# A change to a kernel

A Trainium2 kernel in raw Bass. Each change is traced through the code before it is run; then its result is given, and at the end why.

## The inputs

From the reference program:

~~~python
D_MODEL = 1024
BATCH = 1
SEQ = 1024
DEPTH = 2
DEC_BATCH = 1
DEC_SEQ = 256
PAST_LEN = 128
N_MIXERS = 2
N_CONV_LAYERS = (DEPTH + 1) // 2
N_ATTN_LAYERS = DEPTH // 2
CONV_WIDTH = 31
N_HEADS = 16
HEAD_DIM = D_MODEL // N_HEADS
N_KV_HEADS = 4
GROUP = N_HEADS // N_KV_HEADS
WINDOW = 128
BLOCK = 128
D_FF = 2752
FFN_CONV_WIDTH = 3
LN_EPS = 1e-5
NEG_BIG = -1e30
DEEPNORM_ALPHA = (2.0 * DEPTH) ** 0.25
DEEPNORM_BETA = (8.0 * DEPTH) ** -0.25
kernel_name = "hybrid_conformer_swa_convffn_encoder"
_drawn_inputs = setup_inputs
def setup_inputs(seed: int = 0) -> dict:
    key = jax.random.key(seed)
    ks = jax.random.split(key, 32)
    D, F, KVD = D_MODEL, D_FF, N_KV_HEADS * HEAD_DIM
    nA, nB = N_CONV_LAYERS, N_ATTN_LAYERS
    def nrm(k, shape, scale):
        return jax.random.normal(k, shape, jnp.float32) * scale
    def gain(k, shape):
        return 1.0 + nrm(k, shape, 0.02)
    beta = DEEPNORM_BETA
    w_k = nrm(ks[10], (nB, D, KVD), D ** -0.5)
    w_v = nrm(ks[11], (nB, D, KVD), D ** -0.5 * beta)
    return {
        "x_prompt": nrm(ks[0], (BATCH, SEQ, D), 1.0),
        "x_sample": nrm(ks[1], (DEC_BATCH, DEC_SEQ, D), 1.0),
        "conv_w_pw1": nrm(ks[2], (nA, D, 2 * D), D ** -0.5),
        "conv_b_pw1": nrm(ks[3], (nA, 2 * D), 0.02),
        "conv_w_dw": nrm(ks[4], (nA, CONV_WIDTH, D), CONV_WIDTH ** -0.5),
        "conv_b_dw": nrm(ks[5], (nA, D), 0.02),
        "conv_norm_g": gain(ks[6], (nA, D)),
        "conv_norm_b": nrm(ks[7], (nA, D), 0.02),
        "conv_w_pw2": nrm(ks[8], (nA, D, D), D ** -0.5 * beta),
        "conv_b_pw2": nrm(ks[9], (nA, D), 0.02),
        "attn_w_q": nrm(ks[12], (nB, D, N_HEADS * HEAD_DIM), D ** -0.5),
        "attn_w_kv": jnp.concatenate([w_k, w_v], axis=-1),
        "attn_w_o": nrm(ks[13], (nB, N_HEADS * HEAD_DIM, D), D ** -0.5 * beta),
        "attn_sink": nrm(ks[14], (nB, N_HEADS), 0.5),
        "ffn_w_up": nrm(ks[15], (DEPTH, D, 2 * F), D ** -0.5),
        "ffn_w_dw": nrm(ks[16], (DEPTH, FFN_CONV_WIDTH, 2 * F), FFN_CONV_WIDTH ** -0.5),
        "ffn_b_dw": nrm(ks[17], (DEPTH, 2 * F), 0.02),
        "ffn_w_down": nrm(ks[18], (DEPTH, F, D), F ** -0.5 * beta),
        "ln_mix_g": gain(ks[19], (DEPTH, D)),
        "ln_mix_b": nrm(ks[20], (DEPTH, D), 0.02),
        "ln_ffn_g": gain(ks[21], (DEPTH, D)),
        "ln_ffn_b": nrm(ks[22], (DEPTH, D), 0.02),
    }
def setup_inputs(seed=0):
    import zlib
    import numpy as np
    out = dict(_drawn_inputs(seed))
    spreads = {}
    factors = {'conv_b_pw1': 8.0,
     'conv_b_dw': 6.591,
     'conv_norm_g': 22.647,
     'conv_norm_b': 24.206,
     'conv_b_pw2': 21.607,
     'attn_sink': 8.0,
     'ffn_b_dw': 6.666}
    for name, (base, spread) in spreads.items():
        noise = np.random.default_rng([zlib.crc32(name.encode()), seed]).standard_normal(out[name].shape)
        drawn = base * np.exp(spread * noise) if base else spread * noise
        out[name] = __import__('jax').numpy.asarray(drawn.astype(out[name].dtype))
    for name, factor in factors.items():
        out[name] = (out[name] * factor).astype(out[name].dtype)
    return out
~~~

## The kernel

This version passes the check below. Parts that the changes do not touch are left out, as marked.

~~~python
from contextlib import ExitStack
import concourse.bass as bass
from concourse import mybir
F32 = mybir.dt.float32
F32R = mybir.dt.float32r
I32 = mybir.dt.int32
ALU = mybir.AluOpType
ACT = mybir.ActivationFunctionType
AX_X = mybir.AxisListType.X
P = 128
HALF = 512
RAW = 4
RING = 8
class Count:
# ... lines 15 to 18 left out
    def one(self):
        self.n += 1
        return 1
# ... lines 22 to 25 left out
        before = self.n
# ... lines 27 to 31 left out
def trunk(nc, w, out_prompt, out_sample, residual_dram):
    D = w["x_prompt"].shape[2]
    S0, S1 = w["x_prompt"].shape[1], w["x_sample"].shape[1]
    T = S0 + S1
    TT = T // P
    KT = D // P
# ... lines 38 to 56 left out
    CHUNKS = [(0, HALF), (HALF, HALF), (S0, S1)]
# ... lines 58 to 85 left out
    with ExitStack() as ctx:
        def sb(name, shape, dt=F32, where=ctx):
            return where.enter_context(nc.sbuf_tensor(name, shape, dt))
# ... lines 89 to 122 left out
        ident = sb("ident", [P, P])
# ... lines 124 to 138 left out
        stats = sb("stats", [P, 2, 2, 6])
# ... lines 140 to 157 left out
        with ExitStack() as a:
            normed = sb("conv_normed", [P, TT, D], where=a)
# ... lines 160 to 180 left out
        conv = y[:].rearrange("p t d -> p (t d)").rearrange("p (k t) -> p k t", k=KT)
        act_out = [y[:, t0:t1, :].rearrange("p b d -> p (b d)").rearrange("p (k t) -> p k t", k=KT)
                   for t0, t1 in ((0, 4), (4, 8), (8, TT))]
        q_sb = conv
        bank = [ctx.enter_context(nc.psum_tensor(f"bank{i}", [P, HALF], F32)) for i in range(8)]
# ... lines 186 to 196 left out
        vec_step = sem("vec_step")
# ... lines 198 to 210 left out
        conv_done = sem("conv_done")
        ct_turned = sem("conv_tile_turned")
        ct_kept = sem("conv_tile_kept")
# ... lines 214 to 219 left out
        conv_var = sem("conv_variances_ready")
# ... lines 221 to 281 left out
        def cols(t):
            return slice(t * P, (t + 1) * P)
# ... lines 284 to 339 left out
        def probs_T_slot(i, j, par):
# ... lines 341 to 345 left out
            return q_sb[:, GROUP * par:GROUP * (par + 1), cols(TT - 4 + pair)]
# ... lines 347 to 367 left out
        def cell(c):
            j = c % 4
            if c < 8:
                return c // 2, c % 2, [A11, A12][c % 2], slice(0, QUARTER), cols(c // 2)
            if c < 28:
                tile, half, block_of = {2: (j, 0, S2), 3: (j, 0, S3), 4: (j + 4, 0, S1X), 5: (j, 1, S4),
                                        6: (j + 4, 1, A22)}[c // 4]
                return tile, half, block_of, slice(0, QUARTER), cols(j)
            return T0 + j // 2, j % 2, SMP, slice(QUARTER * (j % 2), QUARTER * (j % 2 + 1)), cols(j // 2)
# ... lines 377 to 381 left out
        def _(sp):
# ... lines 383 to 429 left out
            for n in range(2):
                for k in range(KT):
                    row_piece(B_PW2 + n * KT + k, w["conv_w_pw2"][0, cols(k), n * HALF:(n + 1) * HALF])
            def ffn_pieces(layer):
# ... lines 434 to 440 left out
                for g, (t0, t1) in enumerate(D_GROUPS):
                    for f in range(H_STEPS):
                        r, i = base + RAWS_UP + 2 * (H_STEPS * g + f), H_STEPS * g + f
                        if f < FT:
                            for n in range(2):
                                row_piece(r + n, down[cols(f), n * HALF:(n + 1) * HALF])
# ... lines 447 to 463 left out
                        if layer == 1 and g >= 1 and f in OUT_STORES:
                            k = OUT_STORES.index(f)
# ... lines 466 to 499 left out
        EARLY = 4
# ... lines 501 to 510 left out
        TILES_TO = [(c0 + n) // P for c0, n in CHUNKS]
        def last_diag(j):
            where = slice(None), j // TILES_TO[0], cols(j % TILES_TO[0])
# ... lines 514 to 516 left out
        assert (LAST_PAIRS - 1) // TILES_TO[0] < LAST_ROW
# ... lines 518 to 535 left out
        TAIL_ORDER_V = steps("add 0, add 1, add 2, add 3, stats 7, add 4, norm 7, stats 8, add 5, norm 8, stats 9, "
                             "low 7, norm 9, low 8, low 9")
        @block.gpsimd
        def _(pool):
            step = Count()
            pool.memset(ident[:], 0.0).then_inc(pool_step, step.one())
            pool.wait_ge(pool_step, step.now())
            pool.affine_select(out=ident[:], in_=ident[:], compare_op=ALU.not_equal, fill=1.0, base=0,
                               pattern=[[-1, P]], channel_multiplier=1).then_inc(consts_ready, 1)
            pool.memset(eps[:, 0:1], EPS).then_inc(pool_step, step.one())
# ... lines 546 to 557 left out
            pool.iota(dist_i[:], pattern=[[-1, 3 * P]], base=P, channel_multiplier=1).then_inc(pool_step, step.one())
            pool.wait_ge(pool_step, step.now())
            pool.tensor_copy(dist[:], dist_i[:]).then_inc(pool_step, step.one())
            pool.wait_ge(pool_step, step.now())
            pool.affine_select(out=dist[:], in_=dist[:], compare_op=ALU.is_ge, fill=FAR, base=0,
                               pattern=[[1, 3 * P]], channel_multiplier=-1).then_inc(pool_step, step.one())
# ... lines 564 to 587 left out
            def low(p, source):
                pool.wait_ge(piece_hi, p + 1)
                pool.tensor_tensor(WL[:, ring(p), :], source, WH[:, ring(p), :].bitcast(F32), ALU.subtract
# ... lines 591 to 615 left out
            def ffn(layer):
# ... lines 617 to 641 left out
                for i in range(H_ALL):
# ... lines 643 to 645 left out
                    if layer == 1 and g >= 1 and f - 4 in LN_AT:
                        before = D_GROUPS[g - 1]
                        t = before[0] + LN_AT.index(f - 4)
# ... lines 649 to 668 left out
        def _(pe):
# ... lines 670 to 687 left out
            def turn_tile(use, t):
# ... lines 689 to 691 left out
                for half in range(2):
                    if before:
                        pe.wait_ge(turned_lo, 2 * (TT * use + before[-1]) + half + 1)
                    for j in range(4):
                        mm = pe.transpose(bank[TURN_BANK[use][t] + half][:, cols(j)],
                                          y[:, t, cols(4 * half + j)], ident[:])
                    mm.then_inc(turned, 1)
            def turn_cell(layer, c):
# ... lines 700 to 709 left out
                for j in range(4):
                    mm = pe.transpose(bank[CELL_BANK[c]][:, cols(j)], y[:, tile, cols(4 * half + j)], ident[:])
# ... lines 712 to 716 left out
            for t in range(TILES_TO[0]):
                turn_x(t)
            def turn_tables():
                pe.wait_ge(consts_ready, 3)
                pe.wait_ge(tables_landed, 16 * N_TABLE_DMAS)
                pe.wait_ge(turned_lo, 2 * TILES_TO[1])
                for layer in range(DEPTH):
                    for tap in range(4):
                        o = (4 * layer + tap) * CONV_COLS
                        mm = pe.transpose(bank[6][:, o:o + CONV_COLS], ffn_rows[:, layer, tap, :],
                                          ident[0:CONV_COLS, 0:CONV_COLS])
                mm.then_inc(tab_turned, 1)
                for k in range(KT):
                    mm = pe.transpose(bank[7][:, k * TAPS:(k + 1) * TAPS], conv_rows[:, cols(k)],
                                      ident[0:TAPS, 0:TAPS])
                mm.then_inc(tab_turned, 1)
                n = 5 * KT
                pe.transpose(bank[7][:, KT * TAPS:KT * TAPS + n], chan_rows[:, :], ident[0:n, 0:n]
                             ).then_inc(tab_turned, 1)
            def back_first():
                pe.wait_ge(cn_ready, 4)
                pe.wait_ge(ct_kept, TT)
                for k in range(KT):
                    for t in range(4):
                        mm = pe.transpose(bank[k][:, cols(t)], normed[:, t, cols(k)], ident[:])
                    mm.then_inc(cn_turned, 1)
            def back_second(k):
                pe.wait_ge(cn_ready, 8)
                pe.wait_ge(silu_ready, k + 5)
                for t in range(4):
                    mm = pe.transpose(bank[4 + k % 4][:, cols(t)], normed[:, 4 + t, cols(k)], ident[:])
                mm.then_inc(cn_turned, 1)
            def back_third(m):
                pe.wait_ge(cn_ready, TT)
                pe.wait_ge(proj_kept, m + 1)
                for k in (2 * m, 2 * m + 1):
                    for t in range(2):
                        mm = pe.transpose(bank[m][:, cols(2 * (k % 2) + t)], normed[:, 8 + t, cols(k)], ident[:])
# ... lines 755 to 761 left out
                    for k in range(KT):
                        between.get(KT * (q > p) + k, lambda: None)()
                        mm = product(bank[b][:, 0:n], wblock(q, k), xpart(k, c0, n),
                                     k == 0, k == KT - 1, uses=last_chunk and k % 4 == 3)
                return mm
            def tap_pair(b, diagonals, hi, lo, at, n, first, last, done):
                for m, (left, right) in enumerate(((0, hi), (0, lo), (1, hi))):
                    for h, rows in enumerate(HALVES):
                        mm = pe.matmul(bank[b + h][:, 0:n], diagonals[left][rows], right[rows, at:at + n],
                                       start=(first and m == 0), stop=(last and m == 2))
                        if owed[0]:
                            mm.then_inc(piece_used, 1)
                            owed[0] = False
                        if last and m == 2:
                            mm.then_inc(done, 1)
            def conv_taps(c, i, first, ch):
                if ch == 0:
                    pe.wait_ge(diag_ready, i * 2 + c + 1)
                    pe.wait_ge(glu_lo_ready, i * 2 + c + 1)
                if not first or c or ch:
                    pe.wait_ge(acc_ready, i * 24 + 12 * c + 4 * ch)
                c0, n = tap_chunks(TAP_PAIRS)[ch]
                for j in range(TAP_PAIRS):
                    tap_pair(6, (diag[:, 0, j, :], diag[:, 1, j, :]), glu_hi, glu_lo, c0 + V_TAPS + j, n,
                             j == 0, j == TAP_PAIRS - 1, taps_done)
            def last_taps():
                pe.wait_ge(diag_ready, KT)
                pe.wait_ge(glu_lo_ready, KT)
                pe.wait_ge(glu_done, 3 * KT)
                for ch in range(3):
                    if ch != 1:
                        pe.wait_ge(acc_ready, 12 * (KT - 1) + 2 * ch)
                    c0, n = tap_chunks(LAST_PAIRS)[ch]
                    for j in range(LAST_PAIRS):
                        m = min(n, ROW - c0) if j == LAST_PAIRS - 1 else n
                        tap_pair(LAST_BANKS[ch], last_diag(j), last_glu[0], last_glu[1], c0 + j, m,
                                 j == 0, j == LAST_PAIRS - 1, taps_done)
            def pw1_round(i, first):
                for c in range(2):
                    for ch, (c0, n) in enumerate(CHUNKS):
                        s = 3 * c + ch
                        if first and c == 0:
                            pe.wait_ge(turned_lo, 2 * TILES_TO[ch])
                        if ch == 0:
                            pe.wait_ge(piece_split, i * 8 + 4 * c + 2)
                        if not first or s >= 3:
                            pe.wait_ge(glu_done, i * 6 + s - 2)
                        turns = [range(TILES_TO[0], TILES_TO[1]), range(TILES_TO[1], TT)]
                        between = {}
                        if first and c == 0 and ch < 2:
                            between = {4 * (t % 4) + 2: (lambda t=t: turn_x(t)) for t in turns[ch]}
                            if ch == 1:
                                between[12] = turn_tables
                        if ch == 0:
                            between[KT] = lambda c=c: pe.wait_ge(piece_split, i * 8 + 4 * c + 4)
                        pair_chunk(B_PW1 + 4 * c, 2 * ch, 2 * ch + 1, c0, n, ch == 2, between
                                   ).then_inc(pw1_done, 1)
                        if c == 1:
                            conv_taps(0, i, first, ch)
                        elif not first:
                            conv_taps(1, i - 1, False, ch)
# ... lines 823 to 829 stand in the diff
                    turn_conv(t, k)
            pe.wait_ge(conv_done, KT)
# ... lines 832 to 840 stand in the diff
            def projection_bank(use, n, t):
                if n == 0:
                    if t >= 8:
                        pe.wait_ge(proj_kept, N_PROJ * use + t - 7)
                    return bank[t % 8]
                pe.wait_ge(proj_kept, N_PROJ * use + (t + 3 if t < 4 else TT + t - 3))
                return bank[2 + t % 4]
            def project(base, use, n, k, t):
                p = base + n * KT + k
                out = projection_bank(use, n, t) if k == 0 else bank[t % 8 if n == 0 else 2 + t % 4]
                pe.wait_ge(piece_split, p + 1)
                mm = product(out[:, :], xpart(k, t * P, P), (WH[:, ring(p), :], WL[:, ring(p), :]),
                             k == 0, k == KT - 1, uses=(t == TT - 1))
                if k == KT - 1:
                    mm.then_inc(proj_done, 1)
            def out_projection(base, use):
                for t0, t1 in BLOCKS:
                    if use == 1 and t0 > 0:
                        pe.wait_ge(av_lo, len(ATT))
                    b = BLOCKS.index((t0, t1))
                    for k in range(KT):
                        if use == 0:
                            pe.wait_ge(silu_lo, KT * b + k + 1)
                        for t in range(t0, t1):
                            if use == 0 and k == 0:
                                pe.wait_ge(silu_ready, (t + 1, t + 9, 2 * (t - 8) + 18)[b])
                            project(base, use, 0, k, t)
                        if use == 0:
                            back_between(b, k)
                for t in range(TT - 2):
                    for k in range(KT):
                        project(base, use, 1, k, t)
                    if 2 <= t < 6:
                        if t == 2:
                            pe.wait_ge(proj_kept, N_PROJ * use + TT)
                        turn_cell(use, 2 * (t - 2))
                        turn_cell(use, 2 * (t - 2) + 1)
                for k in range(KT):
                    for t in range(TT - 2, TT):
                        project(base, use, 1, k, t)
            back_first()
            out_projection(B_PW2, 0)
            def ffn(layer):
                base = FFN_BASE[layer]
                x0, y0, w0, s0 = UPS_X * layer, UPS_Y * layer, UPS_W * layer, UPS_S * layer
                kept0, summed0, cells0 = KEPT_ALL * layer, SUMMED_ALL * layer, CELLS * layer
                tiles0 = FT * layer
                def block(out, p, x, start, stop, uses=0, between={}, k0=0, more=False):
                    for k in range(QUARTER):
                        between.get(k, lambda: None)()
                        mm = product(out, wblock(p, k), (x[0][:, k0 + k, :], x[1][:, k0 + k, :]),
                                     start and k == 0, stop and k == QUARTER - 1, uses=uses and k == QUARTER - 1,
                                     more=more)
                    between.get(QUARTER, lambda: None)()
                    return mm
                def cells(first):
                    return {k: (lambda c=c: turn_cell(layer, c))
                            for k, c in zip((1, 2, 3, 4), range(first, first + 4))}
                def sections(f):
                    p = base + ROLES * f
                    X, Y, W, Sg = bank[f % 2][:], bank[4][:], bank[5][:], bank[6][:, 0:S1]
# ... lines 902 to 987 left out
                def down_bank_free(g, u):
                    if g > 0:
                        b = D_BANKS[g][u]
                        pe.wait_ge(down_kept, N_DOWN * layer + D_FIRST[g - 1] + D_BANKS[g - 1].index(b) + 1)
# ... lines 992 to 1005 left out
                def down_step(g, f):
# ... lines 1007 to 1010 left out
                    for n in range(2):
# ... lines 1012 to 1014 left out
                        for t in range(t1 - t0):
# ... lines 1016 to 1019 left out
                            if f < FT:
                                mm = product(out, (hi[:, cols(t)], lo[:, cols(t)]), weights, f == 0, False, uses=last)
                            else:
                                mm = pe.matmul(out, hi[:, cols(t)], weights[0], start=False, stop=False)
# ... lines 1024 to 1026 left out
                                pe.matmul(out, hi[:, cols(t)], weights[1], start=False, stop=True
# ... lines 1028 to 1033 left out
                for g in range(3):
                    for f in range(H_STEPS):
                        if layer == 0 and g >= 1 and f - 1 in LN_AT:
                            t = D_GROUPS[g - 1][0] + LN_AT.index(f - 1)
# ... lines 1038 to 1067 left out
            for bank_used in (2, 3):
                pe.wait_ge(down_kept, down_last + D_BANKS[2].index(bank_used) + 1)
            for what, j in END_ORDER:
                if what == "turn":
                    turn_tile(1, j)
                else:
                    pe.wait_ge(turned_lo, 2 * (TT + (TILES_TO[j[1]] if what == "k" else j + 1)))
# ... lines 1075 to 1078 left out
            def scores(i, heads):
# ... lines 1080 to 1083 left out
                for s in heads:
# ... lines 1085 to 1088 left out
                    pe.matmul(bank[SCORE_BANKS[q % 3]][:, 0:len(kb) * P], q_sb[half, GROUP * rr + s // 2, cols(n)],
                              k_sb[half, rr, kb[0] * P:(kb[-1] + 1) * P], start=True, stop=True
                              ).then_inc(score_done, 1)
            def turn_probs(i, j):
# ... lines 1093 to 1096 left out
                for par in range(2):
# ... lines 1098 to 1102 left out
                    for r in range(GROUP):
                        mm = pe.transpose(bank[PROBS_BANKS[u % 3]][:, cols(r)],
                                          probs_of(i)[:, 2 * r + par, c0:c0 + P], ident[:])
# ... lines 1106 to 1146 left out
        def _(act):
# ... lines 1148 to 1164 left out
            def x_high(use, t):
                for half in range(2):
                    act.wait_ge(turned, 2 * (TT * use + t) + half + 1)
                    act.activation(XH[:, 4 * half:4 * half + 4, cols(t)],
                                   bank[TURN_BANK[use][t] + half][:].rearrange("p (k t) -> p k t", t=P), ACT.Copy
# ... lines 1170 to 1183 left out
            def diagonals(c, i):
                act.sem_inc(act_passed, 1)
                for part, table in enumerate((tap_hi[:].bitcast(F32), tap_lo[:])):
                    for j in range(TAP_PAIRS):
                        for half, out in enumerate(HALVES):
                            ins = act.activation(diag[:, part, j, out], ident_half[:], ACT.Copy,
                                                 scale=table[:, bass.ds(i * 2 + c, 1), half, j])
                ins.then_inc(diag_ready, 1)
            def keep_own(c, i, b, ch, shift):
                src, dst = own_columns(ch, shift)
                for h, rows in enumerate(HALVES):
                    act.activation(conv[rows, bass.ds(i * 2 + c, 1), dst], bank[b + h][rows, src], ACT.Identity,
                                   bias=chan[rows, 0, bass.ds(i * 2 + c, 1)]).then_inc(acc_ready, 1)
            def keep_moved(b, ch, shift):
                src, dst = moved_columns(ch, shift)
                for h, rows in enumerate(HALVES):
                    act.activation(moved[rows, dst], bank[b + h][MOVED_FROM[h], src], ACT.Copy
                                   ).then_inc(acc_ready, 1)
            def keep_taps(c, i, first, ch):
                act.wait_ge(taps_done, i * 12 + 6 * c + 2 * ch + 2)
                if ch == 0 and not first:
                    act.wait_ge(moved_added, i * 2 + c)
                act.sem_inc(act_passed, 1)
                keep_own(c, i, 6, ch, TAP_PAIRS)
                keep_moved(6, ch, TAP_PAIRS)
            def last_diagonals(part, first, end):
                table = (last_hi[:].bitcast(F32), last_lo[:])[part]
                for j in range(first, end):
                    for half, out in enumerate(HALVES):
                        ins = act.activation(last_diag(j)[part][:, out], ident_half[:], ACT.Copy,
                                             scale=table[:, half, j:j + 1])
                if part == 1 and end == LAST_PAIRS:
                    ins.then_inc(diag_ready, 1)
            def keep_last_taps():
                act.wait_ge(moved_added, KT - 1)
                for ch in range(3):
                    act.wait_ge(taps_done, 6 * (KT - 1) + 2 * ch + 2)
                    act.sem_inc(act_passed, 1)
                    keep_own(1, KT // 2 - 1, LAST_BANKS[ch], ch, LAST_PAIRS)
                    keep_moved(LAST_BANKS[ch], ch, LAST_PAIRS)
            def gate_high(c, i, out):
                act.wait_ge(glu_done, i * 6 + 3 * c + 3)
                act.activation(out, glu[:, c, :], ACT.Copy).then_inc(glu_hi_ready, 1)
            def pw1_round(i, first, last=False):
                for c in range(2):
                    for ch, (c0, n) in enumerate(CHUNKS):
                        s = 3 * c + ch
                        act.wait_ge(pw1_done, i * 6 + s + 1)
                        act.sem_inc(act_passed, 1)
                        act.activation(conv[:, bass.ds(i * 2 + c, 1), c0:c0 + n], bank[2 * ch + 1][:, 0:n],
                                       ACT.Sigmoid, bias=chan[:, 4, bass.ds(i * 2 + c, 1)]
                                       ).then_inc(sig_ready, 1)
                        if last and c == 1 and ch == 1:
                            last_diagonals(1, 0, LAST_PAIRS // 2)
                        if last and c == 1 and ch == 2:
                            gate_high(c, i, last_glu[0])
                        if c == 1:
                            keep_taps(0, i, first, ch)
                        elif not first:
                            keep_taps(1, i - 1, False, ch)
                        if last and c == 1 and ch == 0:
                            last_diagonals(0, 0, LAST_PAIRS)
                        if last and c == 1 and ch == 1:
                            last_diagonals(1, LAST_PAIRS // 2, LAST_PAIRS)
                    if last and c == 1:
                        keep_last_taps()
                    else:
                        gate_high(c, i, glu_hi[:])
                        diagonals(c, i)
            pw1_round(0, True)
            pw1_round(1, False)
            with act.Fori(2, KT // 2 - 1) as i:
                pw1_round(i, False)
            pw1_round(KT // 2 - 1, False, last=True)
            def conv_deviation(t0, t1):
                act.wait_ge(conv_var, t1)
                act.activation(std[:, t0:t1], mv[:, t0:t1, 1], ACT.Sqrt, bias=eps[:, 0:1]).then_inc(conv_std, 1)
            for t in range(TT):
# ... lines 1262 to 1270 stand in the diff
                act.wait_ge(cn_turned, (k + 1, KT + k + 1, 2 * KT + k // 2 + 1)[b])
                act.activation(act_out[b][:, k, :], source, ACT.Silu, bias=chan[:, 2, k:k + 1],
                               scale=chan[:, 1, k:k + 1]).then_inc(silu_ready, 1)
            def silu_high(b, k):
                c0, n = CHUNKS[b]
                act.wait_ge(silu_ready, KT * b + k + 1)
                act.activation(XH[:, k, c0:c0 + n], act_out[b][:, k, :], ACT.Copy).then_inc(silu_hi, 1)
            def load_residual(b):
                act.wait_ge(silu_lo, KT * (b + 1))
                for t in range(*BLOCKS[b]):
                    act.dma_start(y[:, t, :], x_rows[t]).then_inc(res_landed[t], 16)
            silu(0, 0)
            silu_high(0, 0)
            silu(0, 1)
            silu(0, 2)
            silu(0, 3)
            for k in range(4, KT):
                silu_high(0, k - 3)
                silu(0, k)
            for k in range(KT - 3, KT):
                silu_high(0, k)
            act.dma_start(pw2_bias[:], w["conv_b_pw2"][0:1, :].to_broadcast([P, D])).then_inc(bias_landed, 16)
            conv_deviation(EARLY, TT)
            for k in range(KT):
                silu(1, k)
                silu_high(1, k)
                if k == 3:
                    load_residual(0)
            load_residual(1)
            for k in range(KT):
                silu(2, k)
                silu_high(2, k)
            load_residual(2)
            load_gains(0)
            def ffn(layer):
                base, r0, mix, use = FFN_BASE[layer], RAW_BASE[layer], 2 * layer, 2 * layer + 1
                x0, y0, w0, s0 = UPS_X * layer, UPS_Y * layer, UPS_W * layer, UPS_S * layer
                tiles0 = (FT + 1) * layer
                stored = RES_FFN + 2 * layer
                def keep_residual(t):
                    act.wait_ge(ln_ready, TT * mix + t + 1)
                    store_residual(t)
                def cell_high(c):
                    _, _, into, k, at = cell(c)
                    act.wait_ge(cell_turned, CELLS * layer + c + 1)
                    if c == 24:
                        act.wait_ge(ln_ready, TT * (mix + 1))
                    act.activation(into[0][:, k, at], bank[CELL_BANK[c]][:].rearrange("p (k t) -> p k t", t=P),
                                   ACT.Copy).then_inc(cell_hi, 1)
                def cells_high(first):
                    for c in range(first, first + 4):
                        cell_high(c)
                def high(p, source):
                    act.wait_ge(piece_used, base + p - RING + 1)
                    act.activation(WH[:, ring(base + p), :], source, ACT.Copy).then_inc(piece_hi, 1)
                def role_high(f, j):
                    r = r0 + 4 * f
                    if j in (0, 1, 2, 7):
                        of = r + min(j, 3)
                        act.wait_ge(raw_landed[of % RAW], landed(of))
# ... lines 1331 to 1339 left out
                def h_part(i):
# ... lines 1341 to 1346 left out
                    act.activation(hi[0:rows, 0:n], landed_raw[0:rows, 0:n], ACT.Copy).then_inc(h_high, 1)
# ... lines 1348 to 1361 left out
                def centre(out, source, f, part):
                    act.activation(out, source, ACT.Identity, scale=tab(1, part, f), bias=tab(3, part, f)
                                   ).then_inc(ffn_mid, 1)
                def keep(out, source):
                    act.activation(out, source, ACT.Copy).then_inc(up_kept, 1)
# ... lines 1367 to 1498 left out
                for i in range(H_RING, H_ALL):
                    g, f = divmod(i, H_STEPS)
                    before = D_GROUPS[g - 1] if g else (0, 0)
                    def tile_at(step):
                        k = LN_AT.index(step) if step in LN_AT else TT
# ... lines 1504 to 1523 left out
            def scale_out(t):
                act.wait_ge(out_gained, t + 1)
                act.wait_ge(inverse_ready, t + 1)
                act.activation(y[:, t, :], y[:, t, :], ACT.Copy, scale=rstd[:, t:t + 1]).then_inc(out_normed, 1)
            ffn(0)
            unit = 0
            def keep(out, n, scale=1.0):
                nonlocal unit
                act.wait_ge(qkv_done, unit + 1)
                act.activation(out, bank[2 + unit % 2][:, 0:n], ACT.Copy, scale=scale).then_inc(qkv_kept, 1)
# ... lines 1534 to 1547 left out
            def set_sink(i):
                rr = ATT[i][1]
                act.activation(probs_of(i)[:, :, 3 * P].rearrange("p (r s) -> p r s", s=2),
                               sink[:, HEADS * rr:HEADS * (rr + 1)].rearrange("p (s r) -> p r s", s=2),
                               ACT.Copy, scale=-1.0).then_inc(sink_set, 1)
# ... lines 1553 to 1563 left out
            def keep_turned(i, j):
                for par in range(2):
# ... lines 1566 to 1569 left out
                    act.activation(probs_T_slot(i, j, par),
                                   bank[PROBS_BANKS[u % 3]][:].rearrange("p (r t) -> p r t", t=P), ACT.Copy
# ... lines 1572 to 1605 left out
        def _(dve):
            vs = Count()
            def norm_stats(ln, t, written):
                dve.wait_ge(*written)
                for half in range(2):
                    dve.bn_stats(stats[:, t % 2, half, :], y[:, t, half * HALF:(half + 1) * HALF]
                                 ).then_inc(vec_step, vs.one())
                dve.wait_ge(vec_step, vs.now())
                dve.bn_aggr(mv[:, t, :], stats[:, t % 2, :, :]).then_inc(var_ready, 1)
            def norm_apply(ln, t, between=lambda: None):
# ... lines 1616 to 1622 left out
                dve.scalar_tensor_tensor(out=tile, in0=tile, scalar=mv[:, t, 0:1], in1=gain_row,
                                         op0=ALU.subtract, op1=ALU.mult).then_inc(vec_step, vs.one())
                between()
                dve.wait_ge(std_ready, TT * ln + t + 1)
                dve.reciprocal(rstd[:, t:t + 1], std[:, t:t + 1]).then_inc(vec_step, vs.one())
                dve.wait_ge(vec_step, vs.now())
                dve.scalar_tensor_tensor(out=tile, in0=tile, scalar=rstd[:, t:t + 1], in1=shift_row,
                                         op0=ALU.mult, op1=ALU.add).then_inc(ln_ready, 1)
            def x_low(use, t):
                for half in range(2):
                    k = slice(4 * half, 4 * half + 4)
                    dve.wait_ge(turned_hi, 2 * (TT * use + t) + half + 1)
                    dve.tensor_tensor(XL[:, k, cols(t)],
                                      bank[TURN_BANK[use][t] + half][:].rearrange("p (k t) -> p k t", t=P),
                                      XH[:, k, cols(t)].bitcast(F32), ALU.subtract).then_inc(turned_lo, 1)
# ... lines 1638 to 1648 left out
            dve.tensor_tensor(ident_half[:], ident[:, HALVES[0]], ident[:, HALVES[1]], ALU.add).then_inc(tab_kept, 1)
# ... lines 1650 to 1665 left out
            dve.wait_ge(tab_kept, 8)
            dve.tensor_tensor(last_lo[:], last_tab[:], last_hi[:].bitcast(F32), ALU.subtract).then_inc(tab_kept, 1)
            dve.wait_ge(consts_ready, 3)
            dve.memset(glu[:], 0.0).then_inc(vec_step, vs.one())
            dve.wait_ge(vec_step, vs.now())
            def glu_low(c, i, parts=(glu_hi[:], glu_lo[:])):
                dve.wait_ge(glu_hi_ready, i * 2 + c + 1)
                dve.tensor_tensor(parts[1], glu[:, c, :], parts[0].bitcast(F32), ALU.subtract
                                  ).then_inc(glu_lo_ready, 1)
            def conv_taps(c, i, between=lambda: None):
                tap = lambda k: conv_tab[:, bass.ds(i * 2 + c, 1), k]
                dve.wait_ge(acc_ready, i * 24 + 12 * c + 12)
                parts = [(conv[:, bass.ds(i * 2 + c, 1), c0:c0 + n], slice(a0, a0 + n), a0, n)
                         for c0, n, a0 in ((0, S0, 0), (S0, S1, S0 + PAD))]
                dve.tensor_tensor(parts[0][0], parts[0][0], moved[:, parts[0][1]], ALU.add).then_inc(vec_step, vs.one())
                dve.tensor_tensor(parts[1][0], parts[1][0], moved[:, parts[1][1]], ALU.add).then_inc(moved_added, 1)
                for k in range(V_TAPS):
                    last = k == V_TAPS - 1
                    for second, (out, _, a0, n) in enumerate(parts):
                        if k == 0:
                            if second:
                                dve.wait_ge(moved_added, i * 2 + c + 1)
                            else:
                                dve.wait_ge(vec_step, vs.now())
                        else:
                            dve.wait_ge(vec_step, vs.now() - (0 if last and second else 1))
                        ins = dve.scalar_tensor_tensor(out=out, in0=glu[:, c, a0 + k:a0 + k + n], scalar=tap(k), in1=out,
                                                       op0=ALU.mult, op1=ALU.add)
                        if not last:
                            ins.then_inc(vec_step, vs.one())
                    if k == 3:
                        between()
                ins.then_inc(conv_done, 1)
            def last_sums():
                for ch, (c0, n) in enumerate(CHUNKS):
                    dve.wait_ge(acc_ready, 12 * (KT - 1) + 4 * min(ch + 2, 3))
                    a0 = GLU_COL[ch] - PAD
                    dve.tensor_tensor(conv[:, KT - 1, c0:c0 + n], conv[:, KT - 1, c0:c0 + n], moved[:, a0:a0 + n], ALU.add
                                      ).then_inc(conv_done, 1)
            def conv_round(i, first, last=False):
                for c in range(2):
                    if not first:
                        dve.wait_ge(conv_done, i * 2 + c - 1)
                    for ch, (c0, n) in enumerate(CHUNKS):
                        s = 3 * c + ch
                        dve.wait_ge(sig_ready, i * 6 + s + 1)
                        dve.scalar_tensor_tensor(
                            out=glu[:, c, GLU_COL[ch]:GLU_COL[ch] + n], in0=bank[2 * ch][:, 0:n],
                            scalar=chan[:, 3, bass.ds(i * 2 + c, 1)],
                            in1=conv[:, bass.ds(i * 2 + c, 1), c0:c0 + n],
                            op0=ALU.add, op1=ALU.mult).then_inc(glu_done, 1)
                    if last and c == 1:
                        glu_low(1, i, last_glu)
                        conv_taps(0, i)
                    elif c == 1:
                        conv_taps(0, i, lambda: glu_low(1, i))
                    elif first:
                        glu_low(0, 0)
                    else:
                        conv_taps(1, i - 1, lambda: glu_low(0, i))
            vs.rounds(dve, KT // 2 - 1, conv_round, 2 * (1 + 2 * (V_TAPS - 1)))
# ... lines 1727 to 1736 stand in the diff
                t0, t1 = ((0, EARLY), (EARLY, TT))[part]
                dve.wait_ge(conv_std, part + 1)
                dve.reciprocal(rstd[:, t0:t1], std[:, t0:t1]).then_inc(vec_step, vs.one())
                dve.wait_ge(vec_step, vs.now())
                dve.wait_ge(conv_var, t1)
            def silu_low(b, k):
                c0, n = CHUNKS[b]
                dve.wait_ge(silu_hi, KT * b + k + 1)
                dve.tensor_tensor(XL[:, k, c0:c0 + n], act_out[b][:, k, :], XH[:, k, c0:c0 + n].bitcast(F32),
                                  ALU.subtract).then_inc(silu_lo, 1)
            def conv_norm(t):
                dve.tensor_scalar(normed[:, t, :], normed[:, t, :], mv[:, t, 0:1], rstd[:, t:t + 1],
                                  ALU.subtract, ALU.mult).then_inc(cn_ready, 1)
# ... lines 1750 to 1755 stand in the diff
                conv_stats(t)
                silu_low(0, t - EARLY - 1)
            conv_deviations(1)
            for t in range(4, 7):
                conv_norm(t)
                silu_low(0, t + 1)
            conv_norm(7)
            for k in range(KT):
                silu_low(1, k)
                if k < 2:
                    conv_norm(8 + k)
            def ffn(layer):
                use, mix, base, r0 = layer, 2 * layer, FFN_BASE[layer], RAW_BASE[layer]
                kept0, tiles0 = KEPT_ALL * layer, (FT + 1) * layer
                x0, y0, w0 = UPS_X * layer, UPS_Y * layer, UPS_W * layer
                mid0, t0_ready = MID_ALL * layer, T_ALL * layer
                def add(n, t):
                    m, half = n * TT + t, slice(n * HALF, (n + 1) * HALF)
                    dve.wait_ge(proj_done, N_PROJ * use + m + 1)
                    dve.tensor_tensor(y[:, t, half], y[:, t, half], bank[t % 8 if n == 0 else 2 + t % 4][:], ALU.add
                                      ).then_inc(proj_kept, 1)
                def add_and_stats(t):
                    add(1, t)
                    norm_stats(mix, t, (proj_kept, N_PROJ * use + TT + t + 1))
                def cell_low(c):
                    _, _, into, k, at = cell(c)
                    dve.wait_ge(cell_hi, CELLS * layer + c + 1)
                    dve.tensor_tensor(into[1][:, k, at], bank[CELL_BANK[c]][:].rearrange("p (k t) -> p k t", t=P),
                                      into[0][:, k, at].bitcast(F32), ALU.subtract).then_inc(cell_lo, 1)
                def cells_low(first):
                    for c in range(first, first + 4):
                        cell_low(c)
                def weight_sums(f, between=lambda: None):
                    r, done, sums = r0 + 4 * f, base + ROLES * f, t0_ready + 4 * f
                    b12, b11, b21, b22 = (raw[:, (r + j) % RAW, :] for j in range(4))
                    dve.wait_ge(raw_landed[r % RAW], landed(r))
                    dve.wait_ge(raw_landed[(r + 1) % RAW], landed(r + 1))
                    dve.wait_ge(piece_split, done + 2)
                    dve.tensor_tensor(b11, b12, b11, ALU.subtract).then_inc(t_ready, 1)
                    dve.wait_ge(raw_landed[(r + 3) % RAW], landed(r + 3))
                    dve.wait_ge(t_ready, sums + 1)
                    dve.tensor_tensor(t2_sum[:], b22, b11, ALU.subtract).then_inc(t_ready, 1)
                    between()
                    dve.tensor_tensor(b12, b22, b12, ALU.subtract).then_inc(t_ready, 1)
                    dve.wait_ge(raw_landed[(r + 2) % RAW], landed(r + 2))
                    dve.wait_ge(piece_split, done + 3)
                    dve.wait_ge(t_ready, sums + 2)
                    dve.tensor_tensor(b21, b21, t2_sum[:], ALU.subtract).then_inc(t_ready, 1)
                def rest_weight_sum():
                    r = r0 + 4 * FT
                    b1, b2 = raw[:, r % RAW, :], raw[:, (r + 1) % RAW, :]
                    dve.wait_ge(raw_landed[(r + 1) % RAW], landed(r + 1))
                    dve.wait_ge(piece_split, base + ROLES * FT + 1)
                    dve.tensor_tensor(b1, b2, b1, ALU.subtract).then_inc(t_ready, 1)
                def sum_bank(rows, b):
                    dve.tensor_tensor(rows, rows, b[:], ALU.add).then_inc(up_summed, 1)
                def sum_c11(f):
                    dve.wait_ge(ffn_y, y0 + f + 1)
                    dve.wait_ge(up_kept, kept0 + 4 * f + 1)
                    sum_bank(gate[:, 0:HALF], bank[4])
# ... lines 1816 to 1823 left out
                def tap(out, source, f, part, k):
                    n = source.shape[1]
                    to, at = (slice(1, n), slice(0, n - 1)) if k == 0 else (slice(0, n - 1), slice(1, n))
                    column = ffn_tab[:, layer, k, 2 * FT if f == FT else f + FT * part:][:, 0:1]
                    return dve.scalar_tensor_tensor(out=out[:, to], in0=source[:, at], scalar=column, in1=out[:, to],
                                                    op0=ALU.mult, op1=ALU.add)
                def gate_sample_taps(f):
                    dve.wait_ge(ffn_mid, mid0 + 4 * f + (2 if f == 0 else 1))
                    out, source = gate_out[:, S0:T], bank[6][:, 0:S1]
                    tap(out, source, f, 0, 0).then_inc(vec_step, vs.one())
                    dve.wait_ge(vec_step, vs.now())
                    tap(out, source, f, 0, 2).then_inc(gate_sample, 1)
                def gate_main_taps(f):
                    dve.wait_ge(ffn_mid, mid0 + 4 * f + (1 if f == 0 else 2))
                    out, source = gate_out[:, 0:S0], gate[:]
                    tap(out, source, f, 0, 0).then_inc(vec_step, vs.one())
                    dve.wait_ge(vec_step, vs.now())
                    tap(out, source, f, 0, 2).then_inc(gate_taps, 1)
                def up_all_taps(f):
                    main, sample = (up_out[:, 0:S0], up[:]), (up_out[:, S0:T], bank[7 if f % 2 == 0 else 2][:, 0:S1])
                    dve.wait_ge(ffn_mid, mid0 + 4 * f + 3)
                    tap(*main, f, 1, 0).then_inc(vec_step, vs.one())
                    dve.wait_ge(ffn_mid, mid0 + 4 * f + 4)
                    tap(*sample, f, 1, 0).then_inc(vec_step, vs.one())
                    dve.wait_ge(vec_step, vs.now() - 1)
                    tap(*main, f, 1, 2).then_inc(up_taps, 1)
                    dve.wait_ge(vec_step, vs.now())
# ... lines 1851 to 1890 left out
                for t in range(TT):
                    dve.wait_ge(res_landed[t], 16 * (2 * use + 1))
                    if use == 0:
                        dve.wait_ge(bias_landed, 16)
                        dve.scalar_tensor_tensor(out=y[:, t, :], in0=y[:, t, :], scalar=ALPHA,
                                                 in1=pw2_bias[:], op0=ALU.mult, op1=ALU.add
                                                 ).then_inc(vec_step, vs.one())
                        dve.wait_ge(vec_step, vs.now())
# ... lines 1899 to 1948 left out
                for i in range(H_RING, H_ALL):
                    g, f = divmod(i, H_STEPS)
                    before = D_GROUPS[g - 1] if g else (0, 0)
                    def tile_at(step):
                        k = LN_AT.index(step) if step in LN_AT else TT
# ... lines 1954 to 1969 left out
                if layer == 0:
                    for what, j in TAIL_ORDER_V:
                        if what == "add":
                            add_down(2, j)
                        elif what == "stats":
# ... lines 1975 to 1993 left out
            dve.scalar_tensor_tensor(out=dist[:], in0=dist[:], scalar=-1.0, in1=dist[:], op0=ALU.mult,
                                     op1=ALU.max).then_inc(vec_step, vs.one())
            dve.wait_ge(vec_step, vs.now())
# ... lines 1997 to 2018 left out
            def heads_high(i):
                n, rr = ATT[i]
                dve.wait_ge(av_done, KEYS_TO[i + 1])
                dve.tensor_copy(XH[:, GROUP * rr:GROUP * (rr + 1), cols(n)],
                                bank[AV_BANKS[i % 2]][:].rearrange("p (k t) -> p k t", t=P)).then_inc(av_hi, 1)
            def heads_low(i):
                n, rr = ATT[i]
                dve.wait_ge(av_hi, i + 1)
                where = slice(None), slice(GROUP * rr, GROUP * (rr + 1)), cols(n)
# ... lines 2028 to 2037 left out
            dve.tensor_scalar(sink_neg[:], sink[:], -1.0, None, ALU.mult).then_inc(vec_step, vs.one())
            dve.wait_ge(vec_step, vs.now())
# ... lines 2040 to 2087 left out
~~~

## The check

Each version is built for the chip and then run in the instruction-level simulator with its race detector on. The run must end, and the outputs must be finite and agree with the reference within bounds. A version can fail by a data race, a semaphore race, a deadlock, NaN or inf, wrong values, a read of memory that it has not written, or a refusal by the build. The simulator fills memory that was never written with NaN and refuses most reads of bytes that still belong to an earlier tile. The race detector takes semaphore waits and drains, with what follows from them, as order. Queue order serves between TensorE's matmuls and transposes, except in the row-tile case below; on another engine it does not order a compute instruction's write after an earlier compute instruction's read, whatever the distance. It also counts as data races, when nothing orders them, two engines on one PSUM bank and 32-partition quadrant, reads included; two matmuls from different row tiles of one tiling mode into one bank and quadrant; and two Pool instructions in which different Q7 cores both read or both write the same 16 partitions, the cores being counted from each operand's start partition. A wait on an engine's compute instruction covers its earlier compute instructions. Most reads of SBUF or PSUM bytes last written under another tensor's name are refused, padding included.

## Change 1, to the kernel above

~~~diff
--- before.py
+++ after.py
@@ -823,7 +823,7 @@
             rounds(KT // 2, pw1_round)
             last_taps()
             def turn_conv(t, k):
-                return pe.transpose(bank[2 * (t % 2) + k // 4][:, cols(k % 4)], conv[:, k, cols(t)], ident[:])
+                return pe.transpose(bank[2 * (t % 4) + k // 4][:, cols(k % 4)], conv[:, k, cols(t)], ident[:])
             pe.wait_ge(conv_done, KT - 1)
             for t in range(2):
                 for k in range(KT - 1):
@@ -832,9 +832,11 @@
             for t in range(2):
                 turn_conv(t, KT - 1).then_inc(ct_turned, 1)
             for t in range(2, TT):
-                if t in TILES_TO[:2]:
-                    pe.wait_ge(conv_done, KT + 1 + TILES_TO.index(t))
-                pe.wait_ge(ct_kept, t - 1)
+                if t in (2, 3):
+                    pe.wait_ge(conv_done, KT + t - 1)
+                if t >= 4:
+                    pe.wait_ge(ct_kept, t - 3)
+                    pe.wait_ge(conv_var, min(t - 3, EARLY + 1))
                 for k in range(KT):
                     mm = turn_conv(t, k)
                 mm.then_inc(ct_turned, 1)
@@ -1262,9 +1264,9 @@
                 act.wait_ge(ct_turned, t + 1)
                 for half in range(2):
                     ins = act.activation(normed[:, t, half * HALF:(half + 1) * HALF],
-                                         bank[2 * (t % 2) + half][:], ACT.Copy)
+                                         bank[2 * (t % 4) + half][:], ACT.Copy)
                 ins.then_inc(ct_kept, 1)
-                if t == EARLY + 1:
+                if t == EARLY:
                     conv_deviation(0, EARLY)
             def silu(b, k):
                 source = (bank[k][:], bank[4 + k % 4][:], bank[k // 2][:, S1 * (k % 2):S1 * (k % 2 + 1)])[b]
@@ -1727,10 +1729,13 @@
             conv_round(KT // 2 - 1, False, last=True)
             last_sums()
             def conv_stats(t):
-                dve.wait_ge(ct_kept, t + 1)
+                if t <= EARLY:
+                    dve.wait_ge(ct_turned, t + 1)
+                else:
+                    dve.wait_ge(ct_kept, t + 1)
                 for half in range(2):
-                    dve.bn_stats(stats[:, t % 2, half, :], normed[:, t, half * HALF:(half + 1) * HALF]
-                                 ).then_inc(vec_step, vs.one())
+                    source = bank[2 * (t % 4) + half][:] if t <= EARLY else normed[:, t, half * HALF:(half + 1) * HALF]
+                    dve.bn_stats(stats[:, t % 2, half, :], source).then_inc(vec_step, vs.one())
                 dve.wait_ge(vec_step, vs.now())
                 dve.bn_aggr(mv[:, t, :], stats[:, t % 2, :, :]).then_inc(conv_var, 1)
             def conv_deviations(part):
@@ -1750,6 +1755,7 @@
             for t in range(EARLY + 1):
                 conv_stats(t)
             conv_deviations(0)
+            dve.wait_ge(ct_kept, EARLY)
             for t in range(EARLY):
                 conv_norm(t)
             for t in range(EARLY + 1, TT):
~~~

### Trace

1. The diff, in order.
 - PE `turn_conv`: output bank changes from `2 * (t % 2) + k // 4` to `2 * (t % 4) + k // 4`, so banks 0 to 7 instead of 0 to 3.
 - PE loop `for t in range(2, TT)`: `conv_done` waits move to t = 2 and 3; `ct_kept` waits start at t = 4 with `t - 3`; a new `conv_var` wait is added.
 - ACT copy loop: source bank follows the new map; `conv_deviation(0, EARLY)` moves from t = 5 to t = 4.
 - DVE `conv_stats`: for t <= 4 it waits on `ct_turned` and reads PSUM banks `2 * (t % 4) + half`; for t >= 5 it keeps `ct_kept` and `normed`.
 - DVE: `dve.wait_ge(ct_kept, EARLY)` is added before the first `conv_norm` calls.

2. Bank map. With TT = 10: t=0 uses banks 0,1; t=1 uses 2,3; t=2 uses 4,5; t=3 uses 6,7; t=4 uses 0,1; t=5 uses 2,3; t=8 uses 0,1; t=9 uses 2,3. The writes of t = 0 and 1 stay in their old banks, after the same `pe.wait_ge(conv_done, KT - 1)`, so their relation to earlier users is unchanged.

3. Are banks 4 to 7 free at t = 2 and 3? Earlier users are pw1 chunk 2 (banks 4 and 5) and the conv taps (banks 6, 7 and `LAST_BANKS`). At t = 2, `pe.wait_ge(conv_done, KT + t - 1)` is `KT + 1` = 9. `conv_done` gets KT - 1 = 7 from `conv_taps`, then 3 from `last_sums`. The ninth increment is `last_sums` at ch = 1, issued after `dve.wait_ge(acc_ready, 12 * (KT - 1) + 4 * min(ch + 2, 3))` = 84 + 12 = 96. That is every `keep_own` and `keep_moved` of the last round, so ACT has finished with all tap banks. The DVE gating reads of bank 4 are earlier on the engine that makes these increments, and a wait covers earlier instructions. ACT's sigmoid reads precede its keeps. Banks 4 to 7 are free.

4. Is `conv` ready for each tile? Tiles 2 and 3 lie in columns 0 to 511 and need 8; they wait for 9 and 10. Tiles 4 to 7 need 9, tiles 8 and 9 need 10, and t = 3 already waited for `KT + 2` = 10. The total is 7 + 3 = 10, so the wait is reachable. The removed `TILES_TO` waits are covered.

5. Reuse of banks. At t = 4 PE waits `ct_kept` >= 1 and `conv_var` >= 1: ACT's copy and DVE's statistics of tile 0 are complete. At t = 5: 2 and 2. At t = 7: 4 and 4. At t = 8: `ct_kept` >= 5, `conv_var` >= 5, which covers both readers of tile 4 in banks 0,1. At t = 9: 6 and min(6, 5) = 5; tile 5's statistics read `normed`, so only ACT reads banks 2,3 then. Every PE rewrite is ordered after both readers.

6. Could the new waits form a cycle? PE at t = 4 needs `conv_var` 1, which DVE gives after `ct_turned` 1. ACT after copying tile 4 waits `conv_var` >= 4, from tiles 0 to 3, which need `ct_turned` 4 only. DVE's `conv_deviations(0)` waits `conv_std` >= 1, from ACT, then `conv_var` >= 4, already met. PE's t = 8 needs `conv_var` 5, from `conv_stats(4)`, which precedes `conv_deviations(0)`. No cycle appears.

7. Are the new DVE operands legal? `bn_stats` takes one [P, 512] F32 input from PSUM and writes SBUF `stats`. The Trainium skill's PSUM page lets VectorE read PSUM and allows at most one tensor input from there; this has one. The bytes were written by all eight transposes of the tile before `ct_turned` reaches t + 1.

8. Is `normed` written before DVE normalises it in place? The first four `conv_norm` calls follow `ct_kept` >= 4. For tile 4, `conv_stats(5)` already waited `ct_kept` >= 6. Later tiles waited in their own statistics. That part closes. The `stats` slot reused by tile t + 2 is protected because the `vec_step` wait of tile t + 1 follows tile t's `bn_aggr` and covers it.

9. Now the two readers of one bank. For t = 0, ACT runs `act.wait_ge(ct_turned, t + 1)`, then `act.activation(normed[...], bank[2 * (t % 4) + half][:], ACT.Copy)`: bank 0, then bank 1, all 128 partitions. DVE runs `dve.wait_ge(ct_turned, t + 1)`, then `dve.bn_stats(..., source)` with `source = bank[2 * (t % 4) + half][:]`: bank 0, then bank 1, all partitions. Both are released by the same value, `ct_turned` = 1. Does anything put one after the other?
 - DVE has no `ct_kept` wait before tile 0's statistics; its first is after `conv_deviations(0)`.
 - ACT has no `conv_var` wait before copying tiles 0 to 4; `conv_deviation` follows tile 4's copy.
 - PE's increment orders its writes before both readers, not the readers against each other.
 - DVE's internal `vec_step` waits say nothing about ACT.

10. Middle and last trips. For t = 2 both engines read banks 4 and 5 after `ct_turned` >= 3. For t = 4 both read banks 0 and 1 after `ct_turned` >= 5. PE's t = 4 waits order tile 0's reads before tile 4's, but within a tile the pair remains unordered. From t = 5 on DVE reads `normed` after `ct_kept`, which restores an order.

11. Does read against read count? The Trainium skill's PSUM page says that ScalarE and VectorE reads of one bank and quadrant at once raise `PSUM_COLLISION`, reads against reads included. The check likewise counts two engines on one bank and quadrant. The earlier code had only ACT reading these turn banks, with DVE reading the SBUF copy.

12. Weighing. Banks, counts, reuse, values and termination all close. What remains is the pair in step 9: ACT's copy and DVE's `bn_stats` on the same bank and all four quadrants, unordered for tiles 0 to 4. It arises on every schedule, because both are released by one increment and no semaphore chain connects them. No earlier failure of another kind is visible. The forecast is a data race in the form of a PSUM bank conflict, first at bank 0 for tile 0.

Verdict before the run: it fails with a data race (chance of passing: 4 in 100).

### Result

The version failed with a data race.

~~~text
PsumBankConflict: PSUM bank conflict (core 0): Activation READ(bank0) and the earlier DVE READ(bank0) both use PSUM bank 0, partitions 0-31, and nothing orders them: the earlier instruction is DVE instruction #356 and engine Activation is only synchronized with DVE instructions through #353.
Prior Instruction I-24727 : DVE BNStats wait:S[conv_tile_turned]>=1 out=[dt.float32@stats_set:[[24, 128], [1, 6]]] in=[dt.float32@bank0_set:[[512, 128], [1, 512]]]  update:S[vec_step]++1
Current Instruction I-19082 : ACT Activation wait:S[conv_tile_turned]>=1 out=[dt.float32@conv_normed_set:[[10240, 128], [1, 512]]] in=[dt.float32@bank0_set:[[512, 128], [1, 512]], 0, 1, 0] func=ActivationFunctionType.Copy 
~~~

## Trying a fix

Step 9 found this fault. The prior DVE BNStats is `conv_stats(0)` waiting on `conv_tile_turned`>=1; the current ACT instruction is tile 0's copy under the same wait. Both read bank0; ACT knows DVE through #353, not #356. A repair must order both halves of tiles 0 to 4; ACT waiting for `conv_var` keeps the early PSUM statistics.

~~~diff
--- before.py
+++ after.py
@@ -1263,4 +1263,6 @@
             for t in range(TT):
                 act.wait_ge(ct_turned, t + 1)
+                if t <= EARLY:
+                    act.wait_ge(conv_var, t + 1)
                 for half in range(2):
                     ins = act.activation(normed[:, t, half * HALF:(half + 1) * HALF],
~~~

`bn_aggr` waits for both `bn_stats` before raising `conv_var`, so each ACT copy of tiles 0 to 4 follows both DVE reads. The new risk is a cycle: counts 1 to 5 come from `conv_stats(0)` to `conv_stats(4)`, before DVE first waits on ACT directly. PE's tile 4 needs only count 1 of `conv_var` and `ct_kept`. No cycle appears; a hidden bank-reuse fault in left-out lines remains the smaller risk. Chance of passing: 90 in 100.

The patched version passed the check.

The pass confirms that ACT's wait on `conv_var` orders each copy of tiles 0 to 4 after DVE's reads and that no wait blocks; the patched version was not run on a chip. The patch cures the fault and keeps the PSUM statistics, but gives up the overlap of the two reads of a tile. "before DVE first waits on ACT directly" is false: `last_sums` already waits for `acc_ready`, which ACT raises.

## Why change 1 failed

Two engines on one PSUM bank and quadrant need an order, reads included; the rule comes from the check and the message. Before change 1 ACT alone read the output of `turn_conv` in PSUM, and DVE took the SBUF copy after `dve.wait_ge(ct_kept, t + 1)`.

A chip would be exposed to harm too (not run): the Trainium skill's PSUM page measures a ScalarE read with a VectorE read on one bank and quadrant, overlapping in time, as `PSUM_COLLISION`, status 1004, with mostly wrong data for colliding readers.

The trace in hindsight. Step 9 decided it, and step 11 supplied the rule on reads; both hold. Step 3's list of the earlier users of banks 4 to 7 is incomplete: `turn_tables` also transposes into `bank[6]` and `bank[7]`, and the value of `LAST_BANKS` stands in left-out lines; its conclusion is borne out by the pass. Recounted: `conv_done` totals 7 + 3 = 10, the `acc_ready` threshold for its ninth increment is 84 + 12 = 96, and at t = 9 the PE waits are 6 and min(6, 5) = 5. The pass of the patched version supports steps 2 to 8 in the simulator: it keeps the eight-bank map, the `conv_done` waits, both reuse waits and `bn_stats` from PSUM. For step 6 it shows that PE's `conv_var` wait closes no cycle even with a further wait on that semaphore in ACT. No run tested whether PE's `conv_var` wait is still needed: in the patched version `ct_kept` from tiles 0 to 4 already follows `conv_var`.

To carry over. When a second engine's read is moved from an SBUF copy to the PSUM bank that the copying engine reads, check that waits, direct or through other engines, order the two readers, as any two engines' accesses to one bank and quadrant must be ordered; a shared wait on the producer orders neither against the other.
